# A change to a kernel

A Trainium2 kernel in Tile. Each change is traced through the code before it is run; then its result is given, and at the end why.

## The inputs

From the reference program:

~~~python
D_MODEL = 1024
BATCH = 1
SEQ = 256
DEPTH = 2
PLE_DIM = 256
N_ATTN_HEADS = 4
ATTN_HALF_DIM = 64
ATTN_V_DIM = 2 * ATTN_HALF_DIM
ATTN_WIDTH = N_ATTN_HEADS * 2 * ATTN_HALF_DIM
N_RWKV_HEADS = 8
RWKV_HEAD_DIM = 64
RWKV_WIDTH = N_RWKV_HEADS * RWKV_HEAD_DIM
DECAY_LORA = 64
AAA_LORA = 64
GATE_LORA = 128
RWKV_COLS = 3 * RWKV_WIDTH + DECAY_LORA + AAA_LORA + GATE_LORA
N_BRANCHES = 2
IN_COLS = 3 * ATTN_WIDTH + RWKV_COLS + N_BRANCHES * D_MODEL
D_FF = -(-8 * D_MODEL // (3 * 256)) * 256
NUM_BUCKETS = 32
MAX_DISTANCE = 128
Q_BLOCK = 128
NORM_EPS = 1e-6
SUBLN_EPS = 1e-5
GN_EPS = 64e-5
kernel_name = "hybrid_diffattn_rwkv7_gated_block"
_drawn_inputs = setup_inputs
def setup_inputs(seed: int = 0) -> dict:
    key = jax.random.key(seed)
    ks = iter(jax.random.split(key, 40))
    nrm = lambda shape, scale: jax.random.normal(next(ks), shape, jnp.float32) * scale
    gain = lambda shape: 1.0 + nrm(shape, 0.02)
    L, D = DEPTH, D_MODEL
    return {
        "x": nrm((BATCH, SEQ, D), 1.0),
        "p": nrm((DEPTH, BATCH, SEQ, PLE_DIM), 1.0),
        "rel_bias": nrm((NUM_BUCKETS, N_ATTN_HEADS, 2), 0.5),
        "norm_mix": gain((L, D)),
        "w_in": nrm((L, D, IN_COLS), D ** -0.5),
        "lam_q1": nrm((L, ATTN_HALF_DIM), 0.1),
        "lam_k1": nrm((L, ATTN_HALF_DIM), 0.1),
        "lam_q2": nrm((L, ATTN_HALF_DIM), 0.1),
        "lam_k2": nrm((L, ATTN_HALF_DIM), 0.1),
        "attn_subln": gain((L, ATTN_V_DIM)),
        "rwkv_mu": jax.random.uniform(next(ks), (L, RWKV_COLS), jnp.float32, 0.0, 1.0),
        "rwkv_w0": jax.random.uniform(next(ks), (L, RWKV_WIDTH), jnp.float32, -6.0, -1.0),
        "rwkv_w2": nrm((L, DECAY_LORA, RWKV_WIDTH), 0.1 * DECAY_LORA ** -0.5),
        "rwkv_a0": nrm((L, RWKV_WIDTH), 0.5),
        "rwkv_a2": nrm((L, AAA_LORA, RWKV_WIDTH), 0.5 * AAA_LORA ** -0.5),
        "rwkv_g2": nrm((L, GATE_LORA, RWKV_WIDTH), GATE_LORA ** -0.5),
        "rwkv_kk": 0.85 + nrm((L, RWKV_WIDTH), 0.05),
        "rwkv_ka": 1.0 + nrm((L, RWKV_WIDTH), 0.05),
        "rwkv_rk": nrm((L, N_RWKV_HEADS, RWKV_HEAD_DIM), 0.1),
        "rwkv_lnx_w": gain((L, RWKV_WIDTH)),
        "rwkv_lnx_b": nrm((L, RWKV_WIDTH), 0.02),
        "w_out_attn": nrm((L, ATTN_WIDTH, D), ATTN_WIDTH ** -0.5),
        "w_out_rwkv": nrm((L, RWKV_WIDTH, D), RWKV_WIDTH ** -0.5),
        "w_out": nrm((L, D, D), D ** -0.5),
        "norm_ffn": gain((L, D)),
        "w_ffn_gate": nrm((L, D, D_FF), D ** -0.5),
        "w_ffn_up": nrm((L, D, D_FF), D ** -0.5),
        "w_ffn_down": nrm((L, D_FF, D), D_FF ** -0.5),
        "norm_ple": gain((L, D)),
        "w_ple": nrm((L, PLE_DIM, D), PLE_DIM ** -0.5),
        "w_ple_gate": nrm((L, D, D), D ** -0.5),
        "norm_final": gain((D,)),
    }
def setup_inputs(seed=0):
    import zlib
    import numpy as np
    out = dict(_drawn_inputs(seed))
    spreads = {}
    factors = {'attn_subln': 5.231,
     'rwkv_w2': 8.0,
     'rwkv_kk': 3.964,
     'rwkv_ka': 2.772,
     'rwkv_lnx_w': 7.861,
     'rwkv_lnx_b': 6.96,
     'norm_ffn': 3.266,
     'norm_ple': 8.0,
     'norm_final': 2.887}
    for name, (base, spread) in spreads.items():
        noise = np.random.default_rng([zlib.crc32(name.encode()), seed]).standard_normal(out[name].shape)
        drawn = base * np.exp(spread * noise) if base else spread * noise
        out[name] = __import__('jax').numpy.asarray(drawn.astype(out[name].dtype))
    for name, factor in factors.items():
        out[name] = (out[name] * factor).astype(out[name].dtype)
    return out
~~~

## The kernel

This version passes the check below. Parts that the changes do not touch are left out, as marked.

~~~python
import math
from contextlib import ExitStack
import numpy as np
import concourse.bass as bass
import concourse.tile as tile
from concourse import mybir
from concourse._compat import with_exitstack
F32 = mybir.dt.float32
F32R = mybir.dt.float32r
I32 = mybir.dt.int32
AF = mybir.ActivationFunctionType
ALU = mybir.AluOpType
AX = mybir.AxisListType
P = 128
D = 1024
T = 256
L = 2
KT = D // P
DFF = 2816
NF = DFF // P
BPC = 8
NSLOT = 27
LEAD = 2
NSTEP = (4, 7)
NSTEP0 = (7,)
NFIRST = (8, 4)
NWARM = 11
FP0 = dict(pre=1.29, g0=1.05, g=0.75, vt=0.39, rk=1.13, di=1.56, su=0.7, tr=0.36, q0=2.0, q1=1.6, z=0.95, w=1.15,
          w2=0.71, u=2.27, s=1.8, gn0=8.42, gn1=10.4, s8=1.06)
FP1 = dict(pre=1.29, g0=1.05, g=0.75, vt=0.39, rk=1.13, di=1.56, su=0.7, tr=0.36, q0=2.0, q1=1.6, z=0.95, w=1.15,
          w2=0.71, u=2.27, s=1.8, gn0=8.42, gn1=10.4, s8=1.06)
FP = (FP0, FP1)
C_NM, C_NF, C_NP, C_MU, C_A0, C_KK, C_KA, C_LW, C_LB, C_RK, C_SL, C_LAM = (
    0, 8, 16, 24, 38, 42, 46, 50, 54, 58, 62, 63)
NPAR = 67
K_ID, K_TRI, K_MG, K_IND, K_BO, K_ONE, K_P0, K_P1, K_TOP = (
    0, 128, 256, 384, 386, 514, 642, 643, 644)
NCST = 645
def w_in_order():
    rw = [12 + i for i in (12, 13, 4, 5, 6, 7, 0, 1, 2, 3, 8, 9, 10, 11)]
    return rw, list(range(0, 8)), list(range(26, 42))
@with_exitstack
def trunk(ctx: ExitStack, tc: tile.TileContext, x_in, p_in, ws, par, lora, cst, fin, relb, onehot, out):
    nc = tc.nc
    V, A, G, PE = nc.vector, nc.scalar, nc.gpsimd, nc.tensor
    cp = ctx.enter_context(tc.tile_pool(name="cp", bufs=1))
    wp = ctx.enter_context(tc.tile_pool(name="wp", bufs=3))
    sp = ctx.enter_context(tc.tile_pool(name="sp", bufs=NSLOT))
    tp = ctx.enter_context(tc.tile_pool(name="tp", bufs=2))
    ps = ctx.enter_context(tc.tile_pool(name="ps", bufs=3, space=bass.MemoryType.PSUM))
    dp = ctx.enter_context(tc.tile_pool(name="dp", bufs=1, space=bass.MemoryType.DRAM))
    uid = [0]
    def nm(s):
        uid[0] += 1
        return f"{s}_{uid[0]}"
    def slot(shape, dt=F32, s="s"):
        return sp.tile(shape, dt, tag="s", name=nm(s))
    def slot8(shape, dt=F32, s="s8"):
        return sp.tile(shape, dt, tag="s8", bufs=1, name=nm(s))
    def small(shape, dt=F32, tag="sm", bufs=8):
        return tp.tile(shape, dt, tag=tag, bufs=bufs, name=nm(tag))
    def psmm():
        return ps.tile([P, 512], F32, tag="mm", bufs=3, name=nm("mm"))
    def psax():
        return ps.tile([P, 512], F32, tag="ax", bufs=5, name=nm("ax"))
    nblk = ws.shape[1] // P
    class Stream:
        def __init__(self):
            self.pos, self.made = 0, []
        def load(self, cuts=None):
            lo = len(self.made) * BPC
            n = min(BPC, nblk - lo)
            cuts = cuts or (0, n)
            raw = wp.tile([P, BPC * P], F32, tag="raw", bufs=4, name=nm("raw"))
            wh = wp.tile([P, BPC * P], F32R, tag="wh", bufs=3, name=nm("wh"))
            wl = wp.tile([P, BPC * P], F32R, tag="wl", bufs=3, name=nm("wl"))
            for a, b in zip(cuts, cuts[1:]):
                nc.sync.dma_start(out=raw[:, a * P:b * P], in_=ws[:, (lo + a) * P:(lo + b) * P])
            self.made.append((wh, wl))
            return [(raw[:, a * P:b * P], wh[:, a * P:b * P], wl[:, a * P:b * P]) for a, b in zip(cuts, cuts[1:])]
        def part(self, raw, wh, wl):
            A.copy(wh, raw)
            V.tensor_sub(wl, raw, wh.bitcast(F32))
        def make(self):
            for piece in self.load():
                self.part(*piece)
        def take(self, n):
            c, o = divmod(self.pos, BPC)
            assert o + n <= BPC
            while len(self.made) <= min(c + LEAD, (nblk - 1) // BPC):
                self.make()
            wh, wl = self.made[c]
            self.pos += n
            return wh[:, o * P:(o + n) * P], wl[:, o * P:(o + n) * P]
    def three(dst, lh, ll, rh, rl, first, last, **kw):
        PE.matmul(dst, lh, rh, start=first, stop=False, **kw)
        PE.matmul(dst, lh, rl, start=False, stop=False, **kw)
        PE.matmul(dst, ll, rh, start=False, stop=last, **kw)
    def wide_g(st, src, nk, bank=psmm):
        pm = bank()
        k = 0
        while k < nk:
            n = min(nk - k, BPC - st.pos % BPC, 4)
            wh, wl = st.take(n)
            for i in range(n):
                PE.matmul(pm, wh[:, i * P:(i + 1) * P], src[k + i][2], start=k + i == 0, stop=False, skip_group_check=True)
            for i in range(n):
                PE.matmul(pm[:, 0:T], wl[:, i * P:(i + 1) * P], src[k + i][0], start=False, stop=k + i == nk - 1,
                          skip_group_check=True)
            k += n
            yield 0.33 * n
        return pm[:, 0:T], pm[:, T:2 * T]
    def product_g(dst, st, hs, nk):
        k = 0
        while k < nk:
            n = min(nk - k, BPC - st.pos % BPC, 4)
            wh, wl = st.take(n)
            for i in range(n):
                three(dst, wh[:, i * P:(i + 1) * P], wl[:, i * P:(i + 1) * P],
                      hs[k][0], hs[k][1], k == 0, k == nk - 1)
                k += 1
            yield 0.33 * n
    def by_token(dst, x, tb, wh, wl, first, last):
        tk = slice(tb * P, (tb + 1) * P)
        PE.matmul(dst, x[0][:, tk], wh, start=first, stop=False, skip_group_check=True)
        PE.matmul(dst, x[1][:, tk], wh, start=False, stop=False, skip_group_check=True)
        PE.matmul(dst, x[0][:, tk], wl, start=False, stop=last, skip_group_check=True)
    def product(dst, st, hs, nk):
        for _ in product_g(dst, st, hs, nk):
            pass
    def bank_g(st, src, nk):
        pm = psmm()
        for i in range(2):
            yield from product_g(pm[:, i * T:(i + 1) * T], st, src, nk)
        return pm.rearrange("p (a t) -> p a t", a=2)
    def banks(st, src, acc, nk, n=4, prep=None, steps=NSTEP):
        state = {"norm": inv_rms(acc)}
        def step():
            try:
                next(state["norm"])
            except StopIteration as e_:
                state["rs"], state["bc"] = e_.value
                state["norm"] = None
        def gen():
            return bank_g(st, src, nk)
# ... lines 146 to 159 left out
        def stats():
            while state["norm"] is not None:
                step()
            return state["rs"], state["bc"]
        return pair, gen, stats
    def run(g):
        while True:
            try:
                next(g)
            except StopIteration as e_:
                return e_.value
    xs = cp.tile([P, KT, T], F32, name="xs")
    pr = cp.tile([P, L, NPAR], F32, name="pr")
# ... lines 173 to 176 left out
    for _ in range(NWARM):
# ... lines 178 to 186 left out
    cs = cp.tile([P, NCST], F32, name="cs")
    nc.sync.dma_start(out=cs, in_=cst)
    ident = cs[:, K_ID:K_ID + P]
# ... lines 190 to 195 left out
        V.tensor_scalar(out=y, in0=x.bitcast(I32), scalar1=-0.5, scalar2=1595932665.0, op0=ALU.mult, op1=ALU.add)
# ... lines 197 to 199 left out
        V.scalar_tensor_tensor(out=u, in0=t, scalar=-0.703952253, in1=x, op0=ALU.mult, op1=ALU.mult)
        V.scalar_tensor_tensor(out=y1, in0=u, scalar=1.681914091, in1=y, op0=ALU.add, op1=ALU.mult)
# ... lines 202 to 205 left out
        V.scalar_tensor_tensor(out=u, in0=t, scalar=r, in1=x, op0=ALU.mult, op1=ALU.mult)
        V.scalar_tensor_tensor(out=q, in0=u, scalar=-1.25 / r, in1=u, op0=ALU.add, op1=ALU.mult)
        V.scalar_tensor_tensor(out=y2, in0=q, scalar=1.875, in1=y1, op0=ALU.add, op1=ALU.mult)
        return y2
    def pairs(s):
        return slot([P, 2, 2, T], F32R, s)
    def parts_of(t, i):
        return t[:, i, 0], t[:, i, 1], t[:, i].rearrange("p a t -> p (a t)")
    def scaled_parts(g8, first=KT):
        hs, acc, x2 = [], [None], []
        def more(n):
            for k in range(len(hs), min(n, KT)):
                one(k)
        def one(k):
            if k % 2 == 0:
                x2[:] = [pairs("x")]
            xh, xl, both = hs_ = parts_of(x2[0], k % 2)
            g = g8[:, k:k + 1]
            A.activation(xh, xs[:, k], AF.Copy, scale=g)
            V.scalar_tensor_tensor(out=xl, in0=xs[:, k], scalar=g, in1=xh.bitcast(F32), op0=ALU.mult, op1=ALU.subtract)
            hs.append(hs_)
            acc[0] = add_square(acc[0], k)
        more(first)
        return hs, acc, more
    def add_square(acc, k):
        sq = tp.tile([P, T], F32, tag="t1", bufs=3, name=nm("sq"))
        A.square(sq, xs[:, k])
        if acc is None:
            return sq
        a2 = tp.tile([P, T], F32, tag="acc", bufs=2, name=nm("acc"))
        V.tensor_add(a2, acc, sq)
        return a2
    def rms(acc):
        pt = psax()
        for tb in range(2):
            tc.keep_in_program_order(
                PE.matmul(pt[:, tb:tb + 1], acc[0][:, tb * P:(tb + 1) * P], ones[:, 0:1], start=True, stop=True))
        ms = small([P, 2])
        V.tensor_scalar(out=ms, in0=pt[:, 0:2], scalar1=1.0 / D, scalar2=1e-6, op0=ALU.mult, op1=ALU.add)
        return rsqrt(ms, 2, "rs")
    def inv_rms(acc):
        rs = rms(acc)
        R = tp.tile([P, 2, P], F32, tag="t1", bufs=3, name=nm("R"))
        G.tensor_copy(R, rs.unsqueeze(2).broadcast_to([P, 2, P]))
        yield 0.0
        pb = psax()
        for tb in range(2):
            PE.transpose(pb[:, tb * P:(tb + 1) * P], R[:, tb], ident)
        bc = tp.tile([P, T], F32, tag="bc", bufs=2, name=nm("bc"))
        V.tensor_copy(bc, pb[:, 0:T])
        return rs, bc
    def over2(bc):
        return bc.unsqueeze(1).broadcast_to([P, 2, T])
    def split(src, scale, hi, lo):
        A.activation(hi, src, AF.Copy, scale=scale)
        V.scalar_tensor_tensor(out=lo, in0=src, scalar=scale, in1=hi.bitcast(F32),
                               op0=ALU.mult, op1=ALU.subtract)
    bias = cp.tile([P, 8, T], F32, name="bias")
    def bias_load():
        rb = slot([33, 8], F32, "rb")
        oh = slot([33, 384], F32, "oh")
# ... lines 267 to 272 left out
        vd = dp.tile([8, 384], F32, name="vd")
        nc.sync.dma_start(out=vd, in_=vec)
        yield
        vr = dp.tile([P, 8, 384], F32, name="vr")
# ... lines 277 to 282 left out
    def layer(l):
        pl = pr[:, l]
        fp = FP[l]
# ... lines 286 to 294 left out
        lo_sb = cp.tile([P, 3, 512], F32, name=nm("lora"), tag="lora")
        w2x, a2, g2 = lo_sb[0:65, 0], lo_sb[64:128, 1], lo_sb[:, 2]
        omu = small([P, 14], tag="omu", bufs=1)
        V.tensor_scalar(out=omu, in0=pl[:, C_MU:C_MU + 14], scalar1=-1.0, scalar2=1.0, op0=ALU.mult, op1=ALU.add)
# ... lines 299 to 301 left out
        V.tensor_scalar(out=oka, in0=pl[:, C_KA:C_KA + 4], scalar1=-0.5, scalar2=1.0, op0=ALU.mult, op1=ALU.add)
        zpair, zbank, stats = banks(st, hs, acc, KT, NFIRST[l], *((more, NSTEP0) if l == 0 else ()))
        early = {}
        half = [slice(0, 64), slice(64, 128)]
        zl = slot([P, 2, T], F32, "zl")
        zk = slot([P, 4, T], F32, "zk")
        zr = slot([P, 4, T], F32, "zr")
        zv = slot([P, 4, T], F32, "zv")
        qk = [slot([P, 4, T], F32, "q"), slot([P, 4, T], F32, "k")]
        vt = slot([P, 2, 512], F32, "vt")
# ... lines 312 to 315 left out
        def shift_bank(b):
# ... lines 317 to 330 left out
            zp = tp.tile([P, 2, T + 1], F32, tag="g2", bufs=3, name=nm("zp"))
            G.memset(zp[:, :, 0:1], 0.0)
            V.tensor_mul(zp[:, :, 1:T + 1], pm, over2(bc))
            for i in range(2):
                m = rw[2 * b + i] - 12
                zb = tp.tile([P, T], F32, tag="t1", bufs=3, name=nm("zb"))
# ... lines 337 to 342 left out
        def gate_bank(b):
            if b % 2 == 0:
                ta.append(slot([P, 4, T], F32, "ta"))
            pm = yield from zbank()
            d_ = ta[b // 2][:, 2 * (b % 2):2 * (b % 2) + 2]
            V.tensor_mul(d_, pm, over2(stats()[1]))
            A.activation(d_, d_, AF.Tanh, scale=0.5)
        oa = slot([P, 2, 4, P], F32, "oa")
        osum = small([P, 2, 4], tag="os", bufs=1)
        def attention_lambda():
            lp = small([P, 2], tag="lp", bufs=1)
            V.tensor_mul(lp, pl[:, C_LAM:C_LAM + 4:2], pl[:, C_LAM + 1:C_LAM + 4:2])
            plm = psax()
            PE.matmul(plm[:, 0:2], ones, lp, start=True, stop=True)
            le = small([P, 2], tag="le", bufs=1)
            A.activation(le, plm[:, 0:2], AF.Exp)
            lam = small([P, 1], tag="lam", bufs=1)
            V.scalar_tensor_tensor(out=lam, in0=le[:, 0:1], scalar=lam_init, in1=le[:, 1:2],
                                   op0=ALU.add, op1=ALU.subtract)
            return lam
        def scores(hd):
            e_ = tp.tile([P, 2, 384], F32, tag="e", bufs=1, name=nm("e"))
# ... lines 365 to 384 left out
            W_ = tp.tile([P, 384], F32, tag="aW", bufs=1, name=nm("W"))
# ... lines 386 to 390 left out
        def weighted(hd, W_):
# ... lines 392 to 394 left out
            WT = tp.tile([P, 384], F32, tag="WT", bufs=1, name=nm("WT"))
# ... lines 396 to 403 left out
            for tb in range(2):
                junk = tp.tile([P, P], F32, tag="acc", bufs=2, name=nm("junk"))
                A.activation(junk, pav[:, tb * P:(tb + 1) * P], AF.Square, accum_out=osum[:, tb, hd:hd + 1])
        def attention_norm():
            V.tensor_scalar(out=osum, in0=osum, scalar1=1.0 / P, scalar2=1e-5, op0=ALU.mult, op1=ALU.add)
            orr = rsqrt(osum.rearrange("p a b -> p (a b)"), 8)
            oa8 = oa.rearrange("p b h v -> p (b h) v")
            V.tensor_mul(oa8, oa8, orr.unsqueeze(2).broadcast_to([P, 8, P]))
        def attention_out():
            sl = small([P, 1], tag="sl", bufs=1)
            V.tensor_scalar_mul(sl, pl[:, C_SL:C_SL + 1], 1.0 - lam_init)
            for tb in range(2):
                pt = psax()
                for hd in range(4):
                    PE.transpose(pt[:, hd * P:(hd + 1) * P], oa[:, tb, hd], ident)
                tk = slice(tb * P, (tb + 1) * P)
                split(pt.rearrange("p (h t) -> p h t", h=4), sl, oh_[:, :, tk], ol_[:, :, tk])
                yield 0.5
        def branch_bank(g_, b, src):
            pm = yield from bank_g(st, src, 4)
            d_ = ta[g_ + b // 2][:, 2 * (b % 2):2 * (b % 2) + 2]
            V.scalar_tensor_tensor(out=d_, in0=d_, scalar=1.0, in1=pm, op0=ALU.add, op1=ALU.mult)
# ... lines 426 to 463 left out
        def advance():
            try:
                return next(main)
            except StopIteration:
                state["end"] = True
                return 1e9
        def need(b):
            while b not in done:
                advance()
        credit = [0.0]
        def fill(t):
            credit[0] += t
            while credit[0] > 0 and not state["end"]:
                w_ = advance()
                if w_ > 0:
                    credit[0] -= w_
# ... lines 480 to 483 left out
        sg = tp.tile([P, T], F32, tag="sg", bufs=1, name=nm("sg"))
        A.activation(sg, zl[:, 1], AF.Tanh, scale=0.5)
        V.tensor_scalar(out=sg, in0=sg, scalar1=0.5, scalar2=0.5, op0=ALU.mult, op1=ALU.add)
# ... lines 487 to 493 left out
        V.tensor_scalar(out=ld, in0=ld, scalar1=ce, scalar2=ce, op0=ALU.mult, op1=ALU.add)
        need(NFIRST[l] // 2)
        Pd = slot([P, 4, T], F32, "Pd")
        Pi = slot([P, 4, T], F32, "Pi")
        for jp in range(2):
            pc = psax()
            for jj in range(2):
                for tb in range(2):
                    j = 2 * jp + jj
                    PE.matmul(pc[:, jj * T + tb * P:jj * T + (tb + 1) * P],
                              ld[:, tb, j * P:(j + 1) * P], tri, start=True, stop=True)
            A.activation(Pd[:, 2 * jp:2 * jp + 2], pc.rearrange("p (j t) -> p j t", j=2), AF.Exp)
            A.activation(Pi[:, 2 * jp:2 * jp + 2], pc.rearrange("p (j t) -> p j t", j=2), AF.Exp, scale=-1.0)
        th = slot([P, 4, T], F32, "th")
        for jp in range(2):
            pa = psax()
            for jj in range(2):
                j = 2 * jp + jj
                PE.matmul(pa[:, jj * T:(jj + 1) * T], a2[:, j * P:(j + 1) * P], zl[64:128, 0], start=True, stop=True)
                A.activation(th[:, j], pa[:, jj * T:(jj + 1) * T], AF.Tanh, scale=0.5, bias=ha0[:, j:j + 1])
# ... lines 514 to 527 left out
        V.tensor_scalar(out=km, in0=pss[:, 0:16], scalar1=1e-24, scalar2=None, op0=ALU.max)
        ky = rsqrt(km, 16)
        KR = slot([P, 16, 64], F32, "KR")
        A.copy(KR, ky.unsqueeze(2).broadcast_to([P, 16, 64]))
        need(NFIRST[l] // 2 + 2)
        kn = slot([P, 4, T], F32, "kn")
        for jp in range(2):
            pb = psax()
            for jj in range(2):
                for tb in range(2):
                    o = ((2 * jp + jj) * 2 + tb) * 2
                    PE.transpose(pb[:, (jj * 2 + tb) * P:(jj * 2 + tb + 1) * P], KR[:, o:o + 2].rearrange("p a b -> p (a b)"),
                                 ident)
            V.tensor_mul(kn[:, 2 * jp:2 * jp + 2], kk[:, 2 * jp:2 * jp + 2], pb.rearrange("p (j t) -> p j t", j=2))
            fill(fp['pre'] * 0.6)
        kp = slot([P, 4, T], F32, "kp")
        V.tensor_mul(kp, zk, kq)
        fill(fp['pre'])
        def pt16(ap):
            return ap.rearrange("p j (c t) -> p (j c) t", c=4)
        RA = [[slot([P, 8, P], F32, "RA") for _ in range(2)] for _ in range(2)]
        NK = slot8([P, 16, 2, 64], F32, "NK")
        nb = slot([P, 4, T], F32, "nb")
        V.scalar_tensor_tensor(out=nb, in0=th, scalar=1.0, in1=kn, op0=ALU.add, op1=ALU.mult)
        fill(fp['pre'])
        V.scalar_tensor_tensor(out=NK[:, :, 0], in0=pt16(nb), scalar=-0.5, in1=pt16(Pi), op0=ALU.mult, op1=ALU.mult)
        fill(fp['pre'])
        V.tensor_mul(NK[:, :, 1], pt16(kp), pt16(Pi))
        fill(fp['pre'])
        for jp in range(2):
            js = slice(2 * jp, 2 * jp + 2)
            for e in range(2):
                h = half[e]
                ra = RA[e][jp]
                A.copy(ra[h, :, 0:1], pt16(kn[:, js])[h, :, 0:1])
                V.tensor_mul(ra[h, :, 1:64], pt16(kn[:, js])[h, :, 1:64], pt16(Pd[:, js])[h, :, 0:63])
                V.tensor_mul(ra[h, :, 64:128], pt16(zr[:, js])[h], pt16(Pd[:, js])[h])
                fill(fp['pre'])
        PC = small([P, 16], tag="PC", bufs=1)
        A.copy(PC.unsqueeze(2), pt16(Pd)[:, :, 63:64])
        need(6)
        rk = slot([P, 4, T], F32, "rk")
        for j in range(4):
            V.scalar_tensor_tensor(out=rk[:, j], in0=zr[:, j], scalar=pl[:, C_RK + j:C_RK + j + 1], in1=kp[:, j],
                                   op0=ALU.mult, op1=ALU.mult)
        fill(fp['g0'])
        AT = slot([P, 16, 32], F32, "AT")
        RK = [slot([P, 16, 64], F32, "RK") for _ in range(2)]
        L2 = slot([P, 16, 64], F32, "L2")
        quar = [slice(32 * i, 32 * i + 32) for i in range(4)]
        for i in range(4):
            G.memset(L2[quar[i], :, quar[1 - i % 2]], 0.0)
        mg = cs[:, K_MG:K_MG + P]
        def mask4(h, lo):
            n = h.stop - h.start
            return mg[h, lo:lo + 64].unsqueeze(1).broadcast_to([n, 4, 64])
        for j in range(4):
            pgs = [psax(), psax()]
            for c in range(4):
                for e in range(2):
                    PE.matmul(pgs[e][:, c * P:(c + 1) * P], NK[half[e], 4 * j + c].rearrange("p a s -> p (a s)"),
                              RA[e][j // 2][half[e], 4 * (j % 2) + c], start=True, stop=True)
            for e in range(2):
                h, oh = half[e], half[1 - e]
                ra = RA[e][j // 2]
                pg = pgs[e]
                pg3 = pg.rearrange("p (i s) -> p i s", i=4)
                for b in range(2):
                    A.copy(AT[quar[2 * e + b], 4 * j:4 * j + 4], pg3[quar[b], :, quar[b]])
                A.copy(L2[quar[e], 4 * j:4 * j + 4, quar[e]], pg3[0:32, :, 32:64])
                V.tensor_mul(ra[oh, 4 * (j % 2):4 * (j % 2) + 4, 0:64], pg3[64:128, :, 0:64], mask4(half[1], 0))
                V.tensor_mul(RK[e][:, 4 * j:4 * j + 4], pg3[:, :, 64:128], mask4(slice(0, P), 64))
                fill(fp['g'])
        SV = [slot([P, 16, 64], F32, "SV") for _ in range(2)]
        UV = [slot([P, 16, 64], F32, "UV") for _ in range(2)]
        NT = [slot([P, 8, P], F32, "NT") for _ in range(2)]
        for tb in range(2):
            pv = psax()
            for j in range(4):
                PE.transpose(pv[:, j * P:(j + 1) * P], zv[:, j, tb * P:(tb + 1) * P], ident)
            pv4 = pv.rearrange("p (j e v) -> p j e v", j=4, e=2)
            for r in range(2):
                c = 2 * tb + r
                for e in range(2):
                    A.copy(SV[e][half[1 - e], c::4], pv4[half[r], :, e])
                    A.copy(UV[e][64:128, c::4], pv4[half[r], :, e])
            fill(fp['vt'])
        for i4 in range(4):
            pn = psax()
            for i in range(4):
                PE.transpose(pn[:, i * P:(i + 1) * P], NK[:, 4 * i4 + i].rearrange("p a s -> p (a s)"), ident)
            A.copy(NT[i4 // 2][:, 4 * (i4 % 2):4 * (i4 % 2) + 4], pn.rearrange("p (i v) -> p i v", i=4))
            fill(fp['vt'])
        bo = slot([P, 4, T], F32, "bo")
        def bonus(jp):
            pb = psax()
            for jj in range(2):
                PE.matmul(pb[:, jj * T:(jj + 1) * T], bones, rk[:, 2 * jp + jj], start=True, stop=True)
            V.tensor_mul(bo[:, 2 * jp:2 * jp + 2], zv[:, 2 * jp:2 * jp + 2], pb.rearrange("p (j t) -> p j t", j=2))
            fill(fp['rk'])
        def lanes(t):
            return t.rearrange("q p (b j) -> q j p b", b=2)
        p0, p1, p0h = (cs[:, k:k + 1] for k in (K_P0, K_P1, K_TOP))
        dti = tp.tile([P, 16, 32], F32, tag="g2", bufs=3, name=nm("dti"))
        V.transpose(dti, lanes(AT))
        BT = slot([P, 16, 32], F32, "BT")
        G.memset(BT[:, :, 0:16], 0.0)
        A.activation(BT[:, :, 16:32], AT[:, :, 16:32], AF.Copy, scale=p0h)
        fill(fp['di'])
        X = tp.tile([P, 16, 16], F32, tag="X", bufs=1, name=nm("X"))
        V.tensor_scalar_mul(X, dti[:, :, 0:16], p0)
        V.scalar_tensor_tensor(out=X, in0=dti[:, :, 16:32], scalar=p1, in1=X, op0=ALU.mult, op1=ALU.add)
        DD = tp.tile([P, 16, 16], F32, tag="DD", bufs=1, name=nm("DD"))
        G.memset(DD, 0.0)
        G.memset(DD.rearrange("p a b -> p (a b)")[:, 0:256:17], 1.0)
        def diagonal(t):
            return bass.AP(t.tensor, t.offset, [t.ap[0], [8 * 17, 2], [16, 8], [1, 8]])
        D8, X8 = diagonal(DD), diagonal(X)
        V.tensor_copy(D8[:, :, 1, 0:1], X8[:, :, 1, 0:1])
        for t in range(2, 8):
            pd = tp.tile([P, 2, 7, 7], F32, tag="t1", bufs=3, name=nm("pd"))
            V.tensor_mul(pd[:, :, 0:t, 0:t], D8[:, :, 0:t, 0:t].rearrange("p b s c -> p b c s"),
                         X8[:, :, t:t + 1, 0:t].broadcast_to([P, 2, t, t]))
            V.tensor_reduce(out=D8[:, :, t, 0:t], in_=pd[:, :, 0:t, 0:t], axis=AX.X, op=ALU.add)
            fill(fp['su'])
            if t == 5:
                bonus(0)
        u8 = tp.tile([P, 8, 8], F32, tag="u8", bufs=1, name=nm("u8"))
        for dst_, lhs, rhs in ((u8, X[:, 8:16, 0:8], DD[:, 0:8, 0:8]), (DD[:, 8:16, 0:8], DD[:, 8:16, 8:16], u8)):
            p3 = tp.tile([P, 8, 8, 8], F32, tag="g2", bufs=3, name=nm("p3"))
            V.tensor_mul(p3, lhs.unsqueeze(2).broadcast_to([P, 8, 8, 8]),
                         rhs.rearrange("p m s -> p s m").unsqueeze(1).broadcast_to([P, 8, 8, 8]))
            V.tensor_reduce(out=dst_, in_=p3, axis=AX.X, op=ALU.add)
            fill(fp['s8'])
        bonus(1)
        D2 = slot([P, 2, 16, 32], F32, "D2")
        Dt, Ds = D2[:, 0], D2[:, 1]
        for tile_, src in ((Ds, DD.rearrange("p t s -> p s t")), (Dt, DD)):
            ex = tp.tile([P, 16, 32], F32, tag="g2", bufs=3, name=nm("ex"))
            V.tensor_scalar_mul(ex[:, :, 0:16], src, p0)
            V.tensor_scalar_mul(ex[:, :, 16:32], src, p1)
            V.transpose(lanes(tile_), ex)
            fill(fp['tr'])
        Q1 = slot([P, 16, 32], F32, "Q1")
        T3 = slot([P, 16, 32], F32, "T3")
        def blocks(lhs, rhs):
            dst = psax()
            for i in range(16):
                for q in quar:
                    PE.matmul(dst[q, i * 32:(i + 1) * 32], lhs[q, i], rhs[q, i], start=True, stop=True,
                              tile_position=(q.start, q.start))
            return dst.rearrange("p (i s) -> p i s", i=16)
        fill(fp['q0'])
        A.copy(Q1, blocks(BT, Ds))
        fill(fp['q1'])
        V.tensor_add(T3, blocks(Q1, Dt), Dt)
        for e in range(2):
            A.copy(L2[quar[2 + e], :, quar[e]], T3[quar[1 + 2 * e]])
        fill(fp['q1'])
        for e in range(2):
            G.memset(SV[e][half[e], 0::4], 0.0)
        yb = slot([P, 4, T], F32, "yb")
        def four(pt):
            return pt[:, 0:256].rearrange("p (j v) -> p j v", j=4)
        for c in range(4):
            ch = c // 2
            pz = psax()
            for j in range(4):
                for e in range(2):
                    PE.matmul(four(pz)[half[e], j], RA[e][j // 2][:, 4 * (j % 2) + c, 0:64], SV[e][:, 4 * j + c],
                              start=True, stop=True)
            Z = tp.tile([P, 4, 64], F32, tag="Z", bufs=2, name=nm("Z"))
            A.copy(Z, four(pz))
            fill(fp['z'])
            pw = psax()
            for j in range(4):
                for e in range(2):
                    for a in range(2):
                        q, r = quar[2 * e + a], quar[2 * a + e]
                        PE.matmul(four(pw)[r, j], T3[q, 4 * j + c], Z[q, j], start=j == 0, stop=False,
                                  tile_position=(q.start, r.start), skip_group_check=True)
            W1 = tp.tile([P, 4, 64], F32, tag="Z", bufs=2, name=nm("W1"))
            A.copy(W1[0:64], four(pw)[0:64])
            fill(fp['w'])
            pw2 = psax()
            for j in range(4):
                PE.matmul(four(pw2)[64:128, j], L2[0:64, 4 * j + c], W1[0:64, j], start=True, stop=True)
            V.tensor_copy(W1[64:128], four(pw2)[64:128])
            for e in range(2):
                G.tensor_copy(UV[e][0:32, c::4], W1[quar[e]])
            fill(fp['w2'])
            for j in range(4):
                PE.matmul(four(pw)[64:128, j], L2[64:128, 4 * j + c], W1[64:128, j], start=False, stop=j == 3,
                          skip_group_check=True)
            V.tensor_copy(UV[0][32:64, c::4], four(pw)[quar[2]])
            A.copy(UV[1][32:64, c::4], four(pw)[quar[3]])
            fill(fp['u'])
            if c < 3:
                pS = psax()
                for j in range(4):
                    for e in range(2):
                        PE.matmul(four(pS)[half[e], j], NT[j // 2][:, 4 * (j % 2) + c, half[e]], UV[e][:, 4 * j + c],
                                  start=True, stop=True)
                S1 = four(pS)
                if c > 0:
                    S1 = tp.tile([P, 4, 64], F32, tag="Z2", bufs=1, name=nm("S1"))
                for e in range(2):
                    h = half[e]
                    if c > 0:
                        V.tensor_add(S1[h], four(pS)[h], SV[e][h, c::4])
                    V.tensor_mul(SV[e][h, c + 1::4], S1[h], PC[h, c::4].unsqueeze(2).broadcast_to([64, 4, 64]))
                fill(fp['s'])
            if c % 2 == 0:
                continue
            py = [psax(), psax()]
            for j in range(4):
                for e in range(2):
                    for cc in (c - 1, c):
                        if cc > 0:
                            PE.matmul(four(py[e])[half[cc % 2], j], RA[e][j // 2][half[e], 4 * (j % 2) + cc, 64:128],
                                      SV[e][half[e], 4 * j + cc], start=j == 0, stop=False, skip_group_check=True)
            for j in range(4):
                for e in range(2):
                    for cc in (c - 1, c):
                        PE.matmul(four(py[e])[half[cc % 2], j], RK[e][:, 4 * j + cc], UV[e][:, 4 * j + cc],
                                  start=cc == 0 and j == 0, stop=j == 3, skip_group_check=True)
            yc = tp.tile([P, 4, 2, 64], F32, tag="g2", bufs=3, name=nm("yc"))
            ys = tp.tile([P, 4, 2, 64], F32, tag="g2", bufs=3, name=nm("ys"))
            mu = small([P, 4, 2], tag="mu", bufs=1)
            for e in range(2):
                V.tensor_reduce(out=mu[:, :, e], in_=four(py[e]), axis=AX.X, op=ALU.add, negate=True)
                V.scalar_tensor_tensor(out=yc[:, :, e], in0=mu[:, :, e:e + 1].broadcast_to([P, 4, 64]), scalar=1.0 / 64,
                                       in1=four(py[e]), op0=ALU.mult, op1=ALU.add)
            A.square(ys, yc)
            va = small([P, 8], tag="va", bufs=1)
# ... lines 763 to 765 left out
            V.tensor_mul(yc.rearrange("p j e v -> p (j e) v"), yc.rearrange("p j e v -> p (j e) v"),
                         yr.unsqueeze(2).broadcast_to([P, 8, 64]))
            fill(fp['gn0'] if ch == 0 else fp['gn1'])
            pt = psax()
            for j in range(4):
                PE.transpose(pt[:, j * P:(j + 1) * P], yc[:, j].rearrange("p e v -> p (e v)"), ident)
            for j in range(4):
                A.activation(yb[:, j, ch * P:(ch + 1) * P], pt[:, j * P:(j + 1) * P], AF.Identity,
# ... lines 774 to 776 left out
        yl = slot([P, 4, T], F32R, "yl")
        for jp in range(2):
            js = slice(2 * jp, 2 * jp + 2)
            pgate = psax()
            for jj in range(2):
                j = 2 * jp + jj
                PE.matmul(pgate[:, jj * T:(jj + 1) * T], g2[:, j * P:(j + 1) * P], sg, start=True, stop=True)
            V.tensor_add(yb[:, js], yb[:, js], bo[:, js])
            V.tensor_mul(yg[:, js], yb[:, js], pgate.rearrange("p (j t) -> p j t", j=2))
            split(yg[:, js], 1.0, yh[:, js], yl[:, js])
        fill(1e6)
        yrs = [(yh[:, k], yl[:, k]) for k in range(4)]
        ms = []
        for b in range(4):
# ... lines 791 to 797 left out
            ms += [parts_of(m2, k) for k in range(2)]
        def residual(src, nk):
            for n in range(KT):
                for pm in run(wide_g(st, src, nk)):
                    V.tensor_add(xs[:, n], xs[:, n], pm)
        residual(ms, KT)
        hs, acc, _ = scaled_parts(pl[:, C_NF:C_NF + KT])
# ... lines 805 to 807 left out
        for f in range(NF):
# ... lines 809 to 812 left out
            gu = tp.tile([P, 2, T], F32, tag="g2", bufs=3, name=nm("gu"))
# ... lines 814 to 816 left out
            else:
                for i, bank in enumerate((psmm, psax)):
                    ga, gb = run(wide_g(st, hs, KT, bank))
                    gs = tp.tile([P, T], F32, tag="t1", bufs=3, name=nm("gs"))
# ... lines 821 to 823 left out
            t_ = tp.tile([P, T], F32, tag="t1", bufs=3, name=nm("ft"))
# ... lines 825 to 836 left out
        hs, acc, _ = scaled_parts(pl[:, C_NP:C_NP + KT])
# ... lines 838 to 842 left out
        def embed(b):
            pm = run(bank_g(st, pes, 2))
            eh = ehs[b // 2][:, 2 * (b % 2):2 * (b % 2) + 2]
            A.activation(eh, pm, AF.Copy, scale=0.5)
        def gated(b, pm, n, i=0):
            bc = stats()[1]
            gu = tp.tile([P, 2, T], F32, tag="g2", bufs=3, name=nm("gu"))
            gu = gu[:, 0:n] if n == 2 else gu[:, 0]
            r_ = slice(2 * (b % 2), 2 * (b % 2) + 2) if n == 2 else 2 * (b % 2) + i
            x_ = xs[:, 2 * b:2 * b + 2] if n == 2 else xs[:, 2 * b + i]
            V.tensor_mul(gu, pm, over2(bc) if n == 2 else bc)
            A.activation(gu, gu, AF.Tanh, scale=0.5)
            V.scalar_tensor_tensor(out=gu, in0=gu, scalar=1.0, in1=ehs[b // 2][:, r_], op0=ALU.add, op1=ALU.mult)
            V.tensor_add(x_, x_, gu)
# ... lines 857 to 871 left out
    def last_embedding(pes, hs, acc):
# ... lines 873 to 878 left out
        def embed(h):
            pe = [psax(), psax()]
            for k in range(2):
                wh, wl = st.take(4)
                for tb in range(2):
                    by_token(pe[tb], pes[k], tb, wh, wl, k == 0, k == 1)
            for tb in range(2):
                A.activation(eh[h][:, tb], pe[tb], AF.Copy, scale=0.5)
        def turned(h):
            for tb in range(2):
                pt = psax()
                for i in range(4):
                    PE.transpose(pt[:, i * P:(i + 1) * P], xs[:, 4 * h + i, tb * P:(tb + 1) * P], ident)
                V.tensor_add(xe[h][:, tb], pt, eh[h][:, tb])
        def piece(pm, tb, h, i, lo=0, n=512):
            c = slice(lo, lo + n)
            t = tp.tile([P, 512], F32, tag="g2", bufs=3, name=nm("t"))[:, 0:n]
            x_ = xe[h][:, tb, c]
            A.activation(t, pm[:, 0:n], AF.Tanh, scale=rh[:, tb:tb + 1])
            V.tensor_mul(t, t, eh[h][:, tb, c])
            V.tensor_add(x_, x_, t)
            A.activation(t, x_, AF.Square, accum_out=ss[:, tb, i:i + 1])
            V.tensor_mul(y[tb][:, h, c], x_, gb[:, h, c])
        def end(tb, n):
            pre = small([P, 1])
            V.tensor_scalar(out=pre, in0=ss[:, tb, 0:1], scalar1=1.0 / D, scalar2=1e-6, op0=ALU.mult, op1=ALU.add)
            for i in range(1, n):
                ms = small([P, 1])
                V.scalar_tensor_tensor(out=ms, in0=ss[:, tb, i:i + 1], scalar=1.0 / D, in1=pre, op0=ALU.mult, op1=ALU.add)
                pre = ms
            rs = rsqrt(ms, 1)
            A.activation(y[tb][:, 0], y[tb][:, 0], AF.Copy, scale=rs)
            V.tensor_scalar_mul(y[tb][:, 1], y[tb][:, 1], rs)
            for h, q in ((0, nc.scalar if tb else nc.sync), (1, nc.sync)):
                q.dma_start(out=out[tb * P:(tb + 1) * P, h * 512:(h + 1) * 512], in_=y[tb][:, h])
# ... lines 914 to 948 left out
def _blocks(w, cols=P):
    K, N = w.shape
    return w.reshape(K // P, P, N // cols, cols).transpose(1, 2, 0, 3)
# ... lines 952 to 969 left out
def _rows(v):
    return v.reshape(-1, P).T
def _params(inp, l):
    half = lambda v: np.concatenate([v, np.zeros_like(v)])[:, None]
    return np.concatenate([
        _rows(inp["norm_mix"][l]), _rows(inp["norm_ffn"][l]), _rows(inp["norm_ple"][l]), _rows(inp["rwkv_mu"][l]),
        _rows(inp["rwkv_a0"][l]), _rows(inp["rwkv_kk"][l]), _rows(inp["rwkv_ka"][l]), _rows(inp["rwkv_lnx_w"][l]),
        _rows(inp["rwkv_lnx_b"][l]), _rows(inp["rwkv_rk"][l].reshape(-1)), _rows(inp["attn_subln"][l]),
        half(inp["lam_q1"][l]), half(inp["lam_k1"][l]), half(inp["lam_q2"][l]), half(inp["lam_k2"][l])], 1)
def _lora(inp, l):
    o = np.zeros((P, 3, 512), np.float32)
    o[0:64, 0] = inp["rwkv_w2"][l]
    o[64, 0] = inp["rwkv_w0"][l]
    o[64:128, 1] = inp["rwkv_a2"][l]
    o[:, 2] = inp["rwkv_g2"][l]
    return o
# ... lines 986 to 1002 left out
def _onehot():
    d = 255 - np.arange(384)
    n = np.maximum(d, 0)
    nf = np.maximum(n, 16).astype(np.float32)
    large = 16 + (np.log(nf / np.float32(16)) / np.float32(math.log(128 / 16)) * np.float32(16)).astype(np.int32)
    b = np.where(n < 16, n, np.minimum(large, 31))
    b = np.where(d < 0, 32, b)
    o = np.zeros((33, 384), np.float32)
    o[b, np.arange(384)] = 1.0
    return o
def kernel(**inputs):
# ... lines 1014 to 1029 left out
    for k in arrays:
        arrays[k] = np.ascontiguousarray(arrays[k], dtype=np.float32)
        args.append(nc.dram_tensor(k, arrays[k].shape, F32, kind="ExternalInput").ap())
    args.append(nc.dram_tensor("out", (T, D), F32, kind="ExternalOutput").ap())
# ... lines 1034 to 1038 left out
~~~

## The check

Each version is built for the chip and then run in the instruction-level simulator with its race detector on. The run must end, and the outputs must be finite and agree with the reference within bounds. A version can fail by a data race, a semaphore race, a deadlock, NaN or inf, wrong values, a read of memory that it has not written, or a refusal by the build. The simulator fills memory that was never written with NaN and refuses most reads of bytes that still belong to an earlier tile. Tile gives a tile its slot at its first write; tiles of one tag take their slots in the order in which the code first writes them, while other ready work may be reordered; a deadlock over slots is found when the kernel is built. The race detector takes semaphore waits and drains, with what follows from them, as order. Queue order serves between TensorE's matmuls and transposes, except in the row-tile case below; on another engine it does not order a compute instruction's write after an earlier compute instruction's read, whatever the distance. It also counts as data races, when nothing orders them, two engines on one PSUM bank and 32-partition quadrant, reads included; two matmuls from different row tiles of one tiling mode into one bank and quadrant; and two Pool instructions in which different Q7 cores both read or both write the same 16 partitions, the cores being counted from each operand's start partition. A wait on an engine's compute instruction covers its earlier compute instructions. Most reads of SBUF or PSUM bytes last written under another tensor's name are refused, padding included.

## Change 1, to the kernel above

~~~diff
--- before.py
+++ after.py
@@ -55,8 +55,8 @@
         return f"{s}_{uid[0]}"
     def slot(shape, dt=F32, s="s"):
         return sp.tile(shape, dt, tag="s", name=nm(s))
-    def slot8(shape, dt=F32, s="s8"):
-        return sp.tile(shape, dt, tag="s8", bufs=1, name=nm(s))
+    def slot12(shape, dt=F32, s="s12"):
+        return sp.tile(shape, dt, tag="s12", bufs=1, name=nm(s))
     def small(shape, dt=F32, tag="sm", bufs=8):
         return tp.tile(shape, dt, tag=tag, bufs=bufs, name=nm(tag))
     def psmm():
@@ -545,24 +545,25 @@
         fill(fp['pre'])
         def pt16(ap):
             return ap.rearrange("p j (c t) -> p (j c) t", c=4)
-        RA = [[slot([P, 8, P], F32, "RA") for _ in range(2)] for _ in range(2)]
-        NK = slot8([P, 16, 2, 64], F32, "NK")
+        RA = [slot([P, 8, P], F32, "RA") for _ in range(2)]
+        NK = slot12([P, 16, 3, 64], F32, "NK")
         nb = slot([P, 4, T], F32, "nb")
         V.scalar_tensor_tensor(out=nb, in0=th, scalar=1.0, in1=kn, op0=ALU.add, op1=ALU.mult)
         fill(fp['pre'])
         V.scalar_tensor_tensor(out=NK[:, :, 0], in0=pt16(nb), scalar=-0.5, in1=pt16(Pi), op0=ALU.mult, op1=ALU.mult)
+        A.copy(NK[0:64, :, 2], NK[0:64, :, 0])
+        nk = [NK[half[e], :, 1 - e:3 - e].rearrange("p i a s -> p i (a s)") for e in range(2)]
         fill(fp['pre'])
         V.tensor_mul(NK[:, :, 1], pt16(kp), pt16(Pi))
         fill(fp['pre'])
         for jp in range(2):
             js = slice(2 * jp, 2 * jp + 2)
-            for e in range(2):
-                h = half[e]
-                ra = RA[e][jp]
-                A.copy(ra[h, :, 0:1], pt16(kn[:, js])[h, :, 0:1])
-                V.tensor_mul(ra[h, :, 1:64], pt16(kn[:, js])[h, :, 1:64], pt16(Pd[:, js])[h, :, 0:63])
-                V.tensor_mul(ra[h, :, 64:128], pt16(zr[:, js])[h], pt16(Pd[:, js])[h])
-                fill(fp['pre'])
+            ra = RA[jp]
+            A.copy(ra[:, :, 0:1], pt16(kn[:, js])[:, :, 0:1])
+            V.tensor_mul(ra[:, :, 1:64], pt16(kn[:, js])[:, :, 1:64], pt16(Pd[:, js])[:, :, 0:63])
+            fill(fp['pre'])
+            V.tensor_mul(ra[:, :, 64:128], pt16(zr[:, js]), pt16(Pd[:, js]))
+            fill(fp['pre'])
         PC = small([P, 16], tag="PC", bufs=1)
         A.copy(PC.unsqueeze(2), pt16(Pd)[:, :, 63:64])
         need(6)
@@ -572,33 +573,26 @@
                                    op0=ALU.mult, op1=ALU.mult)
         fill(fp['g0'])
         AT = slot([P, 16, 32], F32, "AT")
-        RK = [slot([P, 16, 64], F32, "RK") for _ in range(2)]
+        MK = [[slot([P, 8, P], F32, "MK") for _ in range(2)] for _ in range(2)]
         L2 = slot([P, 16, 64], F32, "L2")
         quar = [slice(32 * i, 32 * i + 32) for i in range(4)]
         for i in range(4):
             G.memset(L2[quar[i], :, quar[1 - i % 2]], 0.0)
         mg = cs[:, K_MG:K_MG + P]
-        def mask4(h, lo):
-            n = h.stop - h.start
-            return mg[h, lo:lo + 64].unsqueeze(1).broadcast_to([n, 4, 64])
         for j in range(4):
             pgs = [psax(), psax()]
             for c in range(4):
                 for e in range(2):
-                    PE.matmul(pgs[e][:, c * P:(c + 1) * P], NK[half[e], 4 * j + c].rearrange("p a s -> p (a s)"),
-                              RA[e][j // 2][half[e], 4 * (j % 2) + c], start=True, stop=True)
+                    PE.matmul(pgs[e][:, c * P:(c + 1) * P], nk[e][:, 4 * j + c],
+                              RA[j // 2][half[e], 4 * (j % 2) + c], start=True, stop=True)
             for e in range(2):
-                h, oh = half[e], half[1 - e]
-                ra = RA[e][j // 2]
-                pg = pgs[e]
-                pg3 = pg.rearrange("p (i s) -> p i s", i=4)
+                pg3 = pgs[e].rearrange("p (i s) -> p i s", i=4)
                 for b in range(2):
-                    A.copy(AT[quar[2 * e + b], 4 * j:4 * j + 4], pg3[quar[b], :, quar[b]])
-                A.copy(L2[quar[e], 4 * j:4 * j + 4, quar[e]], pg3[0:32, :, 32:64])
-                V.tensor_mul(ra[oh, 4 * (j % 2):4 * (j % 2) + 4, 0:64], pg3[64:128, :, 0:64], mask4(half[1], 0))
-                V.tensor_mul(RK[e][:, 4 * j:4 * j + 4], pg3[:, :, 64:128], mask4(slice(0, P), 64))
+                    A.copy(AT[quar[2 * e + b], 4 * j:4 * j + 4], pg3[quar[2 - 2 * e + b], :, quar[b]])
+                A.copy(L2[quar[e], 4 * j:4 * j + 4, quar[e]], pg3[quar[2 - 2 * e], :, 32:64])
+                V.tensor_mul(MK[e][j // 2][:, 4 * (j % 2):4 * (j % 2) + 4], pg3, mg.unsqueeze(1).broadcast_to([P, 4, P]))
                 fill(fp['g'])
-        SV = [slot([P, 16, 64], F32, "SV") for _ in range(2)]
+        S = slot([P, 16, 64], F32, "S")
         UV = [slot([P, 16, 64], F32, "UV") for _ in range(2)]
         NT = [slot([P, 8, P], F32, "NT") for _ in range(2)]
         for tb in range(2):
@@ -609,15 +603,16 @@
             for r in range(2):
                 c = 2 * tb + r
                 for e in range(2):
-                    A.copy(SV[e][half[1 - e], c::4], pv4[half[r], :, e])
-                    A.copy(UV[e][64:128, c::4], pv4[half[r], :, e])
+                    A.copy(UV[e][half[e], c::4], pv4[half[r], :, e])
             fill(fp['vt'])
-        for i4 in range(4):
-            pn = psax()
-            for i in range(4):
-                PE.transpose(pn[:, i * P:(i + 1) * P], NK[:, 4 * i4 + i].rearrange("p a s -> p (a s)"), ident)
-            A.copy(NT[i4 // 2][:, 4 * (i4 % 2):4 * (i4 % 2) + 4], pn.rearrange("p (i v) -> p i v", i=4))
-            fill(fp['vt'])
+        for jp in range(2):
+            pn = [psax(), psax()]
+            for i in range(8):
+                for e in range(2):
+                    PE.transpose(pn[e][:, i * 64:(i + 1) * 64], nk[e][:, 8 * jp + i], ident[half[e], half[e]])
+            for e in range(2):
+                A.copy(NT[jp][:, :, half[e]], pn[e].rearrange("p (i v) -> p i v", i=8))
+                fill(fp['vt'])
         bo = slot([P, 4, T], F32, "bo")
         def bonus(jp):
             pb = psax()
@@ -684,18 +679,21 @@
         for e in range(2):
             A.copy(L2[quar[2 + e], :, quar[e]], T3[quar[1 + 2 * e]])
         fill(fp['q1'])
-        for e in range(2):
-            G.memset(SV[e][half[e], 0::4], 0.0)
         yb = slot([P, 4, T], F32, "yb")
         def four(pt):
             return pt[:, 0:256].rearrange("p (j v) -> p j v", j=4)
         for c in range(4):
             ch = c // 2
             pz = psax()
+            if c > 0:
+                for j in range(4):
+                    for e in range(2):
+                        PE.matmul(four(pz)[half[e], j], RA[j // 2][half[e], 4 * (j % 2) + c, 0:64], S[half[e], 4 * j + c],
+                                  start=j == 0, stop=False, skip_group_check=True)
             for j in range(4):
                 for e in range(2):
-                    PE.matmul(four(pz)[half[e], j], RA[e][j // 2][:, 4 * (j % 2) + c, 0:64], SV[e][:, 4 * j + c],
-                              start=True, stop=True)
+                    PE.matmul(four(pz)[half[e], j], MK[e][j // 2][half[e], 4 * (j % 2) + c, 0:64], UV[e][half[e], 4 * j + c],
+                              start=c == 0 and j == 0, stop=j == 3, skip_group_check=True)
             Z = tp.tile([P, 4, 64], F32, tag="Z", bufs=2, name=nm("Z"))
             A.copy(Z, four(pz))
             fill(fp['z'])
@@ -714,13 +712,13 @@
                 PE.matmul(four(pw2)[64:128, j], L2[0:64, 4 * j + c], W1[0:64, j], start=True, stop=True)
             V.tensor_copy(W1[64:128], four(pw2)[64:128])
             for e in range(2):
-                G.tensor_copy(UV[e][0:32, c::4], W1[quar[e]])
+                G.tensor_copy(UV[e][quar[2 - 2 * e], c::4], W1[quar[e]])
             fill(fp['w2'])
             for j in range(4):
                 PE.matmul(four(pw)[64:128, j], L2[64:128, 4 * j + c], W1[64:128, j], start=False, stop=j == 3,
                           skip_group_check=True)
-            V.tensor_copy(UV[0][32:64, c::4], four(pw)[quar[2]])
-            A.copy(UV[1][32:64, c::4], four(pw)[quar[3]])
+            V.tensor_copy(UV[0][quar[3], c::4], four(pw)[quar[2]])
+            A.copy(UV[1][quar[1], c::4], four(pw)[quar[3]])
             fill(fp['u'])
             if c < 3:
                 pS = psax()
@@ -731,11 +729,8 @@
                 S1 = four(pS)
                 if c > 0:
                     S1 = tp.tile([P, 4, 64], F32, tag="Z2", bufs=1, name=nm("S1"))
-                for e in range(2):
-                    h = half[e]
-                    if c > 0:
-                        V.tensor_add(S1[h], four(pS)[h], SV[e][h, c::4])
-                    V.tensor_mul(SV[e][h, c + 1::4], S1[h], PC[h, c::4].unsqueeze(2).broadcast_to([64, 4, 64]))
+                    V.tensor_add(S1, four(pS), S[:, c::4])
+                V.tensor_mul(S[:, c + 1::4], S1, PC[:, c::4].unsqueeze(2).broadcast_to([P, 4, 64]))
                 fill(fp['s'])
             if c % 2 == 0:
                 continue
@@ -744,12 +739,12 @@
                 for e in range(2):
                     for cc in (c - 1, c):
                         if cc > 0:
-                            PE.matmul(four(py[e])[half[cc % 2], j], RA[e][j // 2][half[e], 4 * (j % 2) + cc, 64:128],
-                                      SV[e][half[e], 4 * j + cc], start=j == 0, stop=False, skip_group_check=True)
+                            PE.matmul(four(py[e])[half[cc % 2], j], RA[j // 2][half[e], 4 * (j % 2) + cc, 64:128],
+                                      S[half[e], 4 * j + cc], start=j == 0, stop=False, skip_group_check=True)
             for j in range(4):
                 for e in range(2):
                     for cc in (c - 1, c):
-                        PE.matmul(four(py[e])[half[cc % 2], j], RK[e][:, 4 * j + cc], UV[e][:, 4 * j + cc],
+                        PE.matmul(four(py[e])[half[cc % 2], j], MK[e][j // 2][:, 4 * (j % 2) + cc, 64:128], UV[e][:, 4 * j + cc],
                                   start=cc == 0 and j == 0, stop=j == 3, skip_group_check=True)
             yc = tp.tile([P, 4, 2, 64], F32, tag="g2", bufs=3, name=nm("yc"))
             ys = tp.tile([P, 4, 2, 64], F32, tag="g2", bufs=3, name=nm("ys"))
~~~

### Trace

1. The diff, hunk by hunk.
   - `slot8` (tag `s8`, bufs=1) becomes `slot12` (tag `s12`, bufs=1). `NSLOT = 27` is not in the diff.
   - `RA` shrinks from four slots to two. `NK` grows from `[P, 16, 2, 64]` to `[P, 16, 3, 64]`. An ACT copy fills `NK[0:64, :, 2]`, and the `nk[e]` views are new.
   - `RA` is written over all 128 partitions instead of by halves.
   - `RK` (two slots) becomes `MK` (four slots). The gram rows of head e=0 swap order, and the `AT`, `L2` and mask sources follow.
   - `SV` (two slots) becomes one `S`. The v rows go into `UV[e][half[e]]`.
   - `NT` is built from 64-row transposes into two banks.
   - The zeroing of `SV` is removed. `pz` becomes an accumulation group of S and v terms.
   - The u rows of `UV` move. The state update and `py` use the new names.

2. Operand order in `nk`. `nk[0] = NK[0:64, :, 1:3]` is (k, n-copy) and `nk[1] = NK[64:128, :, 0:2]` is (n, k). `a` and `s` are adjacent with step 64, so `(a s)` is a contiguous run of 128. Who writes them? Index 0 comes from the `nb` product, index 1 from the `kp` product, index 2 on partitions 0..63 from `A.copy`. `NK[64:128, :, 2]` is never written; neither view names it, so nothing unwritten is read.

3. Gram rows. For e=0, pg rows 0..63 are k and 64..127 are n; for e=1 it is the reverse. `AT` reads `pg3[quar[2 - 2 * e + b]]`: quar 2, 3 for e=0 and quar 0, 1 for e=1, the n rows each time. `L2` reads `quar[2 - 2 * e]`, the first 32 n rows, columns 32:64, as before. Each `pgs[e]` bank is written only from row half e, so no bank receives two row tiles.

4. Mask. The k rows of e=0 now meet `mg[0:64, 0:64]`, whereas the old code used `mask4(half[1], 0)`. Is the upper-left quarter of the mask equal to the lower-left? `_consts` is left out, so this stays open and carries little weight.

5. `UV` against `MK` and `NT`. v is written to `half[e]`. u goes to `quar[2 - 2 * e]`, which is quar 2 for e=0 and quar 0 for e=1, and then to `quar[3]` for e=0 and `quar[1]` for e=1. So `UV[0]` is (v, u) against (k, n), and `UV[1]` is (u, v) against (n, k). All 128 rows are written before the K=128 matmuls of `pS` and `py`. `pz` reads only `UV[e][half[e]]`, already v.

6. `NT`. `nk[e][:, 8 * jp + i]` is [64, 128]. Its transpose with the 64x64 `ident[half[e], half[e]]` is [128, 64] in `pn[e]` columns 64i. Eight of them fill 512 fp32, one bank. Both operands start at partition 64e. The two row tiles write different banks. Block 8jp+i for j=3, c=2 is 14, giving `NT[1][:, 6]`, and the reader uses `4 * (3 % 2) + 2 = 6`. It agrees.

7. Flags of `pz`. At c=0 only the MK matmuls run, with `start` at j=0 for each e. At c=1 the S matmul at j=0 starts and later ones find their bits clear, so they overwrite; MK then adds. The two e write partitions 0..63 and 64..127, hence different quadrants, and each quadrant sees one row tile. A `first_mm` clears only the quadrants written, as the Trainium skill's PSUM page states, so e=1's start leaves e=0's sum intact.

8. State. The old zero at chunk 0 is gone. Is `S[:, 0::4]` read? The S matmuls in `pz` need c > 0, the add needs c > 0, and `py` needs cc > 0. c=0 writes `S[:, 1::4]` first, c=1 adds `S[:, 1::4]` and writes `S[:, 2::4]`, and c=2 writes `S[:, 3::4]`. Closed.

9. Pool copies. `UV[0][64:96]` takes from `W1[0:32]`, and `UV[1][0:32]` from `W1[32:64]`. Reads touch disjoint partitions, and writes touch disjoint partitions of different tiles. No conflict between the pair.

10. Slot count under tag `s`: the old code held RA 4 + RK 2 + SV 2 = 8, the new one RA 2 + MK 4 + S 1 = 7. One fewer is held at the late peak. At the grams it is RA 2 + MK 4 = 6 against 4 + 2 = 6. A slot deadlock is not suggested.

11. Space. The saved slot returns nothing to SBUF, because the pool still reserves `bufs=NSLOT` = 27. `NK` goes from 16*2*64*4 = 8192 to 16*3*64*4 = 12288 bytes. Does that fit? The passing total from printed lines, bytes per partition:
   - `cp`: xs 8192, pr 536, cs 2580, bias 8192, lora 6144. Sum 25644.
   - `wp`: raw 4*4096, wh 3*4096, wl 3*4096. Sum 40960.
   - `sp`: 27*4096 = 110592, plus s8 8192. Sum 118784.
   - `tp`: t1 3072, acc 2048, bc 2048, g2 3*2056 = 6168 (`zp` is the largest), e 3072, aW 1536, WT 1536, sg 1024, X 1024, DD 1024, u8 256, Z 2048, Z2 1024. Sum 25880.
   
   Together these make 211268, and the `small` tags add some hundreds of bytes.

12. The limit. The Trainium skill's SBUF page gives 224 KiB active less 16 KiB of descriptor scratch, about 208 KiB, or 212992 bytes. The old version leaves at most 1724 bytes before the small tiles, consistent with its passing. The new one needs at least 211268 + 4096 = 215364, which is 2372 bytes too many before any small or unseen tile. Could lifetimes help? The pools are all entered on `ctx` and stay open together, and `s12` is a tag with its own buffer, so nothing is shared.

13. Weighing. The dataflow of steps 2 to 9 holds, with the mask quarter unseen; its riskiest new access, the uncleared `S`, is closed by the `c > 0` tests. Allocation comes before any simulation, and its shortage does not depend on a schedule. The forecast is a refusal by the build for lack of SBUF space. The remaining doubt is the exact usable size, given only as approximate.

Verdict before the run: the build refuses it (chance of passing: 12 in 100).

### Result

The version was refused by the build.

~~~text
ValueError: Not enough space for pool "tp" with 26.46875 kb per partition, max_allocated=0 in MemoryType.SB. There was 22.78125 kb per partition left
  Pool allocated at kernel.py:49
  line 1030, in kernel: trunk(tc, *args)
~~~

## Trying a fix

Step 12 found it: `tp` asks 26.46875 KiB and 22.78125 remain, 3776 bytes short, after `s12` took 12288 instead of 8192. Storing each half of `NK` in its own order needs no third block, returns 4096 bytes and keeps `NSLOT`.

~~~diff
--- before.py
+++ after.py
@@ -56,6 +56,6 @@
     def slot(shape, dt=F32, s="s"):
         return sp.tile(shape, dt, tag="s", name=nm(s))
-    def slot12(shape, dt=F32, s="s12"):
-        return sp.tile(shape, dt, tag="s12", bufs=1, name=nm(s))
+    def slot8(shape, dt=F32, s="s8"):
+        return sp.tile(shape, dt, tag="s8", bufs=1, name=nm(s))
     def small(shape, dt=F32, tag="sm", bufs=8):
         return tp.tile(shape, dt, tag=tag, bufs=bufs, name=nm(tag))
@@ -547,13 +547,16 @@
             return ap.rearrange("p j (c t) -> p (j c) t", c=4)
         RA = [slot([P, 8, P], F32, "RA") for _ in range(2)]
-        NK = slot12([P, 16, 3, 64], F32, "NK")
+        NK = slot8([P, 16, 2, 64], F32, "NK")
         nb = slot([P, 4, T], F32, "nb")
         V.scalar_tensor_tensor(out=nb, in0=th, scalar=1.0, in1=kn, op0=ALU.add, op1=ALU.mult)
         fill(fp['pre'])
-        V.scalar_tensor_tensor(out=NK[:, :, 0], in0=pt16(nb), scalar=-0.5, in1=pt16(Pi), op0=ALU.mult, op1=ALU.mult)
-        A.copy(NK[0:64, :, 2], NK[0:64, :, 0])
-        nk = [NK[half[e], :, 1 - e:3 - e].rearrange("p i a s -> p i (a s)") for e in range(2)]
+        for e in range(2):
+            h = half[e]
+            V.scalar_tensor_tensor(out=NK[h, :, 1 - e], in0=pt16(nb)[h], scalar=-0.5, in1=pt16(Pi)[h],
+                                   op0=ALU.mult, op1=ALU.mult)
+        nk = [NK[half[e]].rearrange("p i a s -> p i (a s)") for e in range(2)]
         fill(fp['pre'])
-        V.tensor_mul(NK[:, :, 1], pt16(kp), pt16(Pi))
+        for e in range(2):
+            V.tensor_mul(NK[half[e], :, e], pt16(kp)[half[e]], pt16(Pi)[half[e]])
         fill(fp['pre'])
         for jp in range(2):
~~~

`NK` is 8192 bytes again, so 26.78125 KiB should remain for `tp`, 320 bytes above its need. `nk[0]` stays (k, n) and `nk[1]` stays (n, k), each block fully written, with both Vector inputs starting at one partition. Tag `s` keeps its 27 slots, with fewer tiles late. The main remaining risk is what the refusal hid: the unseen upper-left quarter of `mg`, or the new accumulation groups. Chance of passing: 82 in 100.

The patched version passed the check.

The pass confirms that the smaller `NK` fits and that its two operand orders give right values in the simulator; the patched version was not run on a chip. It cures the fault and keeps the two-slot `RA`, the four-slot `MK` and the single `S`. It gives up the copied block and the two full-height products, now four half-height ones. Lowering `NSLOT` is another place the code shows.

## Why change 1 failed

The deciding rule is that a tag reserves `bufs` slots of its largest tile, used or not, and that all open pools must fit together. It comes from the kernel's pool calls and the build's message. Before the change, a two-block `NK` under its own tag kept the total inside the limit, by 320 bytes. The tiles saved under tag `s` could not replace that margin while `NSLOT` stayed as written.

On a chip. The build refuses this version, so no program exists and nothing reaches a chip.

The trace in hindsight. The forecast was right, and steps 11 and 12 decided it; their totals 211268 and 215364 hold when recounted, as does the excess of 2372 bytes. The real shortage is larger because `tp` asks for 27104 bytes against the 25880 summed from printed lines; small tiles and padding likely make up the rest. The approximate limit, the doubt left in step 13, is borne out within 180 bytes. Step 4 rested on the left-out `_consts`; the patched version keeps the row orders and the mask, and its pass settles in the simulator that the mask serves both. That pass also bears out step 10 in that no slot deadlock appears with 27 slots.

To carry over. When a change enlarges the largest tile of a tag, add up the open pools in bytes with `bufs` as written: slots that fall idle under another tag return no space while its `bufs` and its largest tile stay the same.
